# A change to a kernel

A Trainium2 kernel in raw Bass. Each change is traced through the code before it is run; then its result is given, and at the end why.

## The inputs

From the reference program:

~~~python
D_MODEL = 1024
BATCH = 1
SEQ = 256
DEPTH = 1
CHUNK = 64
EPS = 1e-6
LRU_WIDTH = D_MODEL
LRU_HEADS = 8
LRU_HEAD_DIM = LRU_WIDTH // LRU_HEADS
LRU_CONV = 4
LRU_C = 8.0
CONV_WIDTH = D_MODEL
CONV_GROUPS = 8
CONV_K = 3
N_BRANCHES = 2
IN_COLS = 2 * LRU_WIDTH + 3 * CONV_WIDTH + N_BRANCHES * D_MODEL
PEER_HEADS = 8
PEER_NKEYS = 128
PEER_N = PEER_NKEYS * PEER_NKEYS
PEER_DKEY = 256
PEER_HALF = PEER_DKEY // 2
PEER_TOPK = 16
PEER_BLOCK = 128
DEPTH_2 = 2
N_MIXERS = 4
ROPE_THETA = 500000.0
Q_BLOCK = 128
LN_EPS = 1e-5
RMS_EPS = 1e-6
MAX_POS_OFFSET = 4096
DIFF_HEADS = 8
DIFF_HEAD_DIM = 64
FOX_HEADS = 16
FOX_HEAD_DIM = 64
MLA_HEADS = 16
MLA_NOPE = 64
MLA_ROPE = 32
MLA_V = 64
MLA_Q_RANK = 384
MLA_KV_RANK = 256
MOBA_HEADS = 16
MOBA_HEAD_DIM = 64
MOBA_BLOCK = 256
MOBA_TOPK = 3
MOBA_Q_CHUNK = 32
PARTIAL_ROT = 64 // 4
D_FF = 2816
CONV_WIDTH_2 = 3
DEEPNORM_ALPHA = (2 * DEPTH_2) ** 0.25
DEEPNORM_BETA = (8 * DEPTH_2) ** -0.25
_drawn_inputs = setup_inputs
def setup_inputs(seed=0):
    out = dict(first_inputs(seed))
    for name, value in second_inputs(seed + 1).items():
        if name != "x":
            out[name + "_2"] = value
    return out
def setup_inputs(seed=0):
    import zlib
    import numpy as np
    out = dict(_drawn_inputs(seed))
    spreads = {}
    factors = {'b_a': 37.703,
     'b_x': 25.341,
     'diff_lambda_q2_2': 8.0,
     'diff_lambda_k2_2': 8.0,
     'diff_subln_g_2': 86.277,
     'ffn_conv_b_2': 8.0,
     'diff_lambda_q1_2': 64.0,
     'diff_lambda_k1_2': 8.0}
    for name, (base, spread) in spreads.items():
        noise = np.random.default_rng([zlib.crc32(name.encode()), seed]).standard_normal(out[name].shape)
        drawn = base * np.exp(spread * noise) if base else spread * noise
        out[name] = __import__('jax').numpy.asarray(drawn.astype(out[name].dtype))
    for name, factor in factors.items():
        out[name] = (out[name] * factor).astype(out[name].dtype)
    return out
~~~

## The kernel

This version passes the check below. Parts that the changes do not touch are left out, as marked.

~~~python
import math
from contextlib import ExitStack
import numpy as np
import concourse.bass as bass
from concourse import mybir
F32 = mybir.dt.float32
F32R = mybir.dt.float32r
I32 = mybir.dt.int32
U32 = mybir.dt.uint32
ALU = mybir.AluOpType
ACT = mybir.ActivationFunctionType
AX = mybir.AxisListType
SEQ, D = 256, 1024
PARTS = 128
TB = SEQ // PARTS
KC = D // PARTS
HALF = 512
EPS_RMS, EPS_LN = 1e-6, 1e-5
MIX_GROUPS = 7
HEADS, NKEYS = 8, 128
D_FF = 2816
FF_CHUNKS = D_FF // PARTS
# ... lines 23 to 36 left out
GATHERED = 64
ROUTED = PARTS
GROUPS = (SEQ - ROUTED - GATHERED) // 4
PAIRED = GATHERED // 2
LATE_PAIRS = 2
DUMP = 8
BODY = 8
SLOTS = HEADS * 16
ZERO_PARTS = 16
HOLD = 4
FILLERS = 10
ARENA = 32768
class Chain:
    def __init__(self, eng, sem):
        self.eng, self.sem, self.base, self.n = eng, sem, 0, 0
        self.it, self.per = None, 0
    def enter(self, it, per, rounds_before=0):
        self.it, self.per = it, per
        self.start, self.first = self.base + self.n, rounds_before
# ... lines 56 to 58 left out
        self.base, self.n, self.it = self.start + rounds * self.per, 0, None
    def step(self, ins):
        ins.then_inc(self.sem, 1)
        self.n += 1
        return ins
    def wait(self):
        if self.it is None:
            self.eng.wait_ge(self.sem, self.base + self.n)
        else:
            self.eng.wait_ge(self.sem, (self.it - self.first) * self.per + (self.base + self.n))
# ... lines 69 to 77 left out
RING = 4
# ... lines 79 to 85 left out
class Piece:
    def __init__(self, phase, k, it=0, per=0):
        assert per % RING == 0 or isinstance(it, int)
        self.n = (start_of(phase) if phase else 0) + k
        self.it, self.per = it, per
# ... lines 91 to 102 left out
    def held(self):
# ... lines 104 to 114 left out
    def loads(self):
# ... lines 116 to 118 left out
        p.n, p.it, p.per = self.n + k, self.it, self.per
# ... lines 120 to 124 left out
def piece_v(j, it=0):
    return Piece("outer", j, it, BODY)
def piece_gate(l, n, it=0):
    return Piece(f"ffn{l}", 3 * n - 1 if n else 0, it, 12)
def piece_up(l, n, it=0):
    return Piece(f"ffn{l}", 3 * n if n else 1, it, 12)
def piece_out(l, n, it=0):
# ... lines 132 to 140 left out
def build(nc, x, w_mix, w_gate, w_out, w_query, keys, u_tab, v_tab, diff_qk, diff_v, diff_out,
# ... lines 142 to 144 left out
    with ctx:
        def sb(name, shape, dt=F32):
            return ctx.enter_context(nc.sbuf_tensor(name, shape, dt))
        def sem(name):
            return ctx.enter_context(nc.semaphore(name))
        routed = nc.dram_tensor("routed", (PARTS, NKEYS, ROUTED), F32, kind="Internal").ap()
        acts = nc.dram_tensor("acts", (PARTS, NKEYS, GATHERED), F32, kind="Internal").ap()
        raw = sb("raw", [PARTS, RING * D])
        high = sb("high", [PARTS, RING * D], F32R)
        low = sb("low", [PARTS, RING * D], F32R)
        h_tok = sb("h_tok", [PARTS, TB * D])
        with ExitStack() as over_x:
            v_rows = over_x.enter_context(nc.sbuf_tensor("v_rows", [PARTS, 4 * D], F32))
# ... lines 158 to 167 stand in the diff
        ffn_params = spare[:, 0:2 * FF_CHUNKS * 4]
        subln = sb("subln", [PARTS, PARTS])
        stats = sb("stats", [PARTS, 56])
        with ExitStack() as over_arena:
            def over(name, n, dt=F32R):
                return over_arena.enter_context(nc.sbuf_tensor(name, [PARTS, n], dt))
# ... lines 174 to 178 left out
            over("below_low", 256, F32)
            ol = over("o_low", KC * SEQ)
        with ExitStack() as over_arena:
            def over(name, n, dt=F32R):
# ... lines 183 to 189 stand in the diff
        with ExitStack() as over_arena:
            def over(name, n, dt=F32R):
                return over_arena.enter_context(nc.sbuf_tensor(name, [PARTS, n], dt))
            over("below_merged", 4096, F32)
            merged_h, merged_l = (over(f"merged_{part}", KC * SEQ) for part in ("h", "l"))
        arena = sb("arena", [PARTS, ARENA])
        ps = ctx.enter_context(nc.psum_tensor("ps", [PARTS, 8 * HALF], F32))
        def bank(b, lo=0, n=HALF):
            return ps[:, b * HALF + lo:b * HALF + lo + n]
        def by_tile_and_half(b):
            return bank(b).rearrange("p (t h n) -> p t h n", t=TB, h=2)
        def tiles_of(t):
            return t.rearrange("p (t n) -> p t n", t=TB)
        def half_of(b, h, n, it):
            if isinstance(it, int) and it == 0 and n == 0:
                return by_tile_and_half({4: 4, 5: 3}[b])[:, :, h]
            return tiles_of(bank(b, h * SEQ, SEQ))
        def halves(b):
# ... lines 208 to 217 stand in the diff
            where, i = p.held
            return {"late": late_high, "held": held_high}[where][:, i * D + lo:i * D + lo + n]
        def w_low(p, lo=0, n=D):
            if p.held is None:
                return cols(low, p, lo, n)
            where, i = p.held
            return {"late": late_low, "held": held_low}[where][:, i * D + lo:i * D + lo + n]
        def y_parts(n, count):
            if n < count - HOLD:
                return chunk_of(yh, n % 2), chunk_of(yl, n % 2)
            i = n - (count - HOLD)
            return held_y[:, 2 * i * SEQ:(2 * i + 1) * SEQ], held_y[:, (2 * i + 1) * SEQ:(2 * i + 2) * SEQ]
        def part(lo, n):
            return arena[:, lo:lo + n]
        def at(t, start, n):
            return t[:, bass.ds(start, n)]
        def chunk_of(t, k, lo=0, n=SEQ):
            if len(t.shape) == 3:
# ... lines 236 to 244 stand in the diff
            return sum(1 for i in range(p) if groups_until(i))
# ... lines 246 to 252 left out
        def pair_halves(p, t, t_end):
            two = ps[:, (4 + 2 * (p % 2)) * HALF:(6 + 2 * (p % 2)) * HALF]
            return two.rearrange("p (b h t) -> p b t h", b=2, h=2)[:, :, t:t_end]
        def routed_tokens(p, t):
            b = 3 if p < PAIRS - 1 else 4 + 2 * ((p + 1) % 2)
# ... lines 258 to 263 stand in the diff
        perm = consts[:, PERM:PERM + PARTS]
# ... lines 265 to 280 left out
        WINDOWS, WIDE = D + PARTS + GATHERED, PAIRED - 1 + PAIRED
        windows = h_tok[:, WINDOWS:WINDOWS + 4 * WIDE]
        row_homes = [v_rows[:, D * n:D * (n + 1)] for n in range(4)] + [part(18944 + D * n, D) for n in range(2)] + [part(2048 + D * n, D) for n in range(2)]
        def row_home(n, t):
            return row_homes[2 * (n % 2) + t if n < PAIRED - LATE_PAIRS else 4 + 2 * (n - PAIRED + LATE_PAIRS) + t]
        def window(n, t):
            first = WINDOWS + (2 * (n % 2) + t) * WIDE + n
            return h_tok[:, first:first + PAIRED]
        def centres(n):
# ... lines 290 to 296 stand in the diff
        rows = part(20992, 2 * D)
# ... lines 298 to 301 left out
        h_back = part(24320, TB * D)
# ... lines 303 to 317 left out
        qs = part(tk, 4 * SEQ)
        sc = [part(tk + 1024 + 1024 * n, 1024) for n in range(2)]
        rest = part(tk + 3072, 1024)
# ... lines 321 to 369 left out
        slot_loaded, slot_high, slot_low, slot_done = (
            [sem(f"slot_{what}{s}") for s in range(RING)] for what in ("loaded", "high", "low", "done"))
# ... lines 372 to 376 left out
        scattered, sel_turned, sel_ready = sem("scattered"), sem("sel_turned"), sem("sel_ready")
# ... lines 378 to 385 stand in the diff
        routed_loaded = [sem(f"routed_loaded{n}") for n in range(2)]
# ... lines 387 to 389 left out
        turned_high, xc_high, merged_high, coef_high = (
            sem(n) for n in ("turned_high", "xc_high", "merged_high", "coef_high"))
        xc_low, merged_low, coef_low = (sem(n) for n in ("xc_low", "merged_low", "coef_low"))
        dve_steps, act_steps = sem("dve_steps"), sem("act_steps")
        pool_ready, filler_ready = sem("pool_ready"), sem("filler_ready")
        h_ready, sumsq_ready, var_ready, rstd_ready = (sem(n) for n in ("h_ready", "sumsq_ready", "var_ready", "rstd_ready"))
        tile_done = [sem(f"tile_done{b}") for b in range(TB)]
# ... lines 397 to 403 left out
        q_summed = sem("q_summed")
        q_ready, score_done, sc_ready, sc_used = (sem(n) for n in ("q_ready", "score_done", "sc_ready", "sc_used"))
        shifted_ready, exp_ready, chosen_ready = (sem(n) for n in ("shifted_ready", "exp_ready", "chosen_ready"))
        gelu_ready, coef_ready = sem("gelu_ready"), sem("coef_ready")
# ... lines 408 to 410 left out
        for kind, own in (("diff", ("partners_loaded", "rope_done", "osq_ready", "ovar_ready", "orstd_ready")), ("fox", ("o_high",))):
# ... lines 412 to 464 left out
        def ffn_steps(eng, step, chain=None, steps=0):
# ... lines 466 to 473 left out
            for n in range(17, FF_CHUNKS):
                step(n, 0)
        @block.sync
        def _(sp):
# ... lines 478 to 484 stand in the diff
                for g in range(MIX_GROUPS):
                    if opening(c) and g == 2:
                        sp.dma_start(lambdas, lambdas_in.partition_broadcast(PARTS)).then_inc(small_loaded, 16)
                        sp.dma_start(subln[:, :], subln_in.partition_broadcast(PARTS)).then_inc(small_loaded, 16)
                    load(Piece("mix", g, c, 8), pick(w_mix[g], c))
                load(Piece("mix", 7, c, 8), pick(w_gate, c), 2 * PARTS)
            for b in range(TB):
                sp.dma_start(h_tok[:, b * D:b * D + HALF], x[:, b, 0:HALF]).then_inc(x_loaded[b], 16)
            sp.dma_start(params[:, :], params_in).then_inc(params_loaded, 16)
            rounds(sp, KC, mix_round)
            sp.dma_start(keysT, keys).then_inc(keys_loaded, 16)
# ... lines 496 to 507 left out
            def load_routed(m):
                sp.dma_start(routed_parts[m % 2].rearrange("p (j t) -> p j t", j=4), routed[:, 4 * m:4 * m + 4]).then_inc(routed_loaded[m % 2], 16)
            def outer_step(j):
                if j == NKEYS - 9:
                    sp.wait_ge(coef_low, NKEYS - 24)
                    sp.wait_ge(dumped, 16 * NKEYS // DUMP)
                    sp.wait_ge(h_kept, 16)
                    sp.dma_start(h_back, h_saved).then_inc(h_back_loaded, 16)
                if j == NKEYS - 7:
                    sp.dma_start(rope[:, 0:SEQ].bitcast(I32), positions_in.partition_broadcast(PARTS)).then_inc(pos_loaded, 16)
                if j == NKEYS - 6:
                    sp.dma_start(mask, mask_in).then_inc(mask_loaded, 16)
                if j >= NKEYS - 2:
# ... lines 521 to 528 stand in the diff
                    sp.wait_ge(group_done, GROUPS)
                    sp.wait_ge(scattered, 16 * SLOTS)
                    for m in range(2):
                        load_routed(m)
                if j >= 7 and j % 4 == 3:
                    m = (j + 1) // 4
                    if m < NKEYS // 4:
                        sp.wait_ge(coef_ready, j - 3)
# ... lines 537 to 539 left out
            def attention_weights(kind, v_src, qk_src, out_src):
                if kind == "fox":
                    by_head = cols(raw, Piece("fox_f", 0)).rearrange("p (k h) -> p k h", k=KC)
                    from_head = fox_f.rearrange("p (k h) -> p k h", k=KC)
                    p = Piece("fox_f", 0)
                    sp.wait_ge(slot_low[p.slot], p.before)
# ... lines 546 to 553 stand in the diff
                        load(Piece(f"{kind}_qk", n), qk_src[n])
                    elif n < 2 * HEADS + KC:
                        load(Piece(f"{kind}_out", n - 2 * HEADS), out_src[n - 2 * HEADS])
                def partners(n):
                    s = att_sems[0]
                    sp.wait_ge(s["qk_ready"], n + 1)
                    if n >= 1:
                        sp.wait_ge(s["rope_done"], n)
                    for lo in (0, 64):
                        for to, back in ((0, 8), (8, 0)):
                            sp.dma_start(rot[lo + to:lo + to + 8, :], qk[n % 2][lo + back:lo + back + 8, :]).then_inc(s["partners_loaded"], 16)
                for n in range(8):
                    qk_then_out(n)
                if kind == "diff":
                    sp.wait_ge(c_ready, PAIRED)
# ... lines 569 to 577 left out
            def ffn_weights(l):
                def step(n, it):
                    if n < FF_CHUNKS - 1:
                        load(piece_gate(l, n + 1, it), pick(ffn_in[l], it * 8 + (2 * n + 2)))
                        load(piece_up(l, n + 1, it), pick(ffn_in[l], it * 8 + (2 * n + 3)))
                    load(piece_out(l, n, it), pick(ffn_out[l], it * 4 + n))
# ... lines 584 to 675 left out
        def _(a):
# ... lines 677 to 684 left out
            def sum_squares(k, b, centred):
                if k >= 1:
                    a.wait_ge(h_ready, TB * (k - 1) + b + 1)
# ... lines 688 to 691 left out
                a.activation(squares_of_h[:, b * D:(b + 1) * D], h_tok[:, b * D:(b + 1) * D], ACT.Square,
                             bias=bias, accum_out=sumsq[:, b:b + 1]).then_inc(sumsq_ready, 1)
            def norm(k, k_turn, next_pieces, centred=True, gain=None):
# ... lines 695 to 706 stand in the diff
                evacuate_turned(k_turn, (2, 3), gain)
            def take_high(p, n=D):
                a.wait_ge(slot_loaded[p.slot], p.loads)
                if isinstance(p.before, int) and p.n == start_of("fox_f"):
# ... lines 711 to 717 stand in the diff
            def evacuate_turned(k, quarters, gain=None):
                for n in quarters:
                    a.wait_ge(turned, 4 * k + n + 1)
                    if gain is None:
                        ins = a.activation(turned_part(xh, n), bank(4 + n).rearrange("p (c t) -> p c t", c=4), ACT.Copy)
# ... lines 723 to 729 stand in the diff
            a.activation(stats[:, 46:47], stats[:, 47:48], ACT.Square)
            for b in range(TB):
# ... lines 732 to 796 left out
            for c in range(2, KC - 2):
# ... lines 798 to 804 stand in the diff
                if m >= 1:
                    a.wait_ge(dumped, 16 * m)
                a.activation(stage[:, :].rearrange("p (j t) -> p j t", j=DUMP), gathered_acts(m), ACT.Copy).then_inc(staged, 1)
            def dump_acts(m):
                a.wait_ge(staged, m + 1)
                a.dma_start(acts[:, DUMP * m:DUMP * (m + 1)], stage[:, :].rearrange("p (j t) -> p j t", j=DUMP)).then_inc(dumped, 16)
            def dump_last(m):
                a.wait_ge(gelu_ready, EARLY + PAIRS)
                a.dma_start(acts[:, DUMP * m:DUMP * (m + 1)], gathered_acts(m)).then_inc(dumped, 16)
            def gelu_early(k):
                p = piece_u(k)
                a.wait_ge(slot_done[p.slot], p.done)
                a.activation(part(k * SEQ, SEQ), bank(4 + k % 4, 0, SEQ), ACT.Gelu_apprx_tanh).then_inc(gelu_ready, 1)
            for it in range(ROUNDS):
                for q in range(4):
                    p = piece_query(4 * it + q)
                    a.wait_ge(slot_done[p.slot], p.done)
                    if it >= 1:
                        a.wait_ge(score_done, it)
                    if it >= 1 or q >= 2:
                        a.activation(qs[:, q * SEQ:(q + 1) * SEQ], bank(4 + q, 0, SEQ), ACT.Copy).then_inc(q_ready, 1)
                    ahead(p)
                for k in range(it * OF_ROUND, (it + 1) * OF_ROUND):
                    ahead(piece_u(k))
                    if k % DUMP == 1 and k > DUMP:
                        stage_acts(k // DUMP - 1)
                    if k % DUMP == 2 and k > DUMP:
                        dump_acts(k // DUMP - 1)
# ... lines 833 to 844 left out
            def coef_high_part(j, it=0):
                a.wait_ge(coef_ready, it * BODY + (j + 1))
# ... lines 847 to 853 stand in the diff
                    ins = a.activation(one_hot_w[g % 2][u], iota, ACT.Abs, scale=-1.0, bias=of_j[:, t:t + 1])
# ... lines 855 to 864 left out
            for p in range(PAIRS):
                first, second = piece_u(EARLY + 2 * p), piece_u(EARLY + 2 * p + 1)
                ahead(first)
                if p == PAIRS - 1:
                    coef_high_part(0)
                    coef_high_part(1)
                t = SEQ - 4 * groups_until(p)
                ahead(second)
                if p % (DUMP // 2) == 1:
                    stage_acts((EARLY + 2 * p) // DUMP - 1)
                if p % (DUMP // 2) == 2:
# ... lines 876 to 881 left out
                if p == LEAD - 2:
                    a.wait_ge(sel_turned, 1)
                    a.activation(yh[:, 0:2 * PARTS], bank(0, PARTS, 2 * PARTS), ACT.Copy).then_inc(sel_ready, 1)
                    a.activation(weight, bank(0, 0, PARTS), ACT.Copy).then_inc(sel_ready, 1)
# ... lines 886 to 915 left out
            def attention(kind, s, k_turn):
# ... lines 917 to 947 left out
                def exponentials(it, e):
                    a.wait_ge(s["max_ready"], it * 2 + (e + 1))
                    for m in range(4):
                        n = keys_of(m % 2)
                        src = bank(2 * e + m // 2, m % 2 * SEQ, n) if kind == "diff" else sm[:, m * SEQ:m * SEQ + n]
# ... lines 953 to 1037 left out
            def ffn(l):
# ... lines 1039 to 1054 left out
                def step(n, it):
                    if n + 1 < FF_CHUNKS:
                        hidden(n + 1, it, first=(opening(it) and n == 0))
                        ahead(piece_out(l, n, it))
                hidden(0, first=True)
                ffn_steps(a, step)
            attention("diff", att_sems[0], 3)
# ... lines 1062 to 1073 left out
        def _(pe):
# ... lines 1075 to 1088 left out
            def project_in(p, dst, opens=False):
# ... lines 1090 to 1095 left out
                ins.then_inc(slot_done[p.slot], 1)
            def project_in_halves(p, b):
                pe.wait_ge(slot_low[p.slot], p.count)
                for k in range(KC):
                    pe.matmul(bank(b).rearrange("p (h t) -> p h t", h=2), cols(high, p, k * PARTS, PARTS), both[:, k],
                              start=(k == 0), stop=False)
                    ins = pe.matmul(bank(b, 0, SEQ), cols(low, p, k * PARTS, PARTS), chunk_of(xh, k), start=False, stop=(k == KC - 1))
                ins.then_inc(slot_done[p.slot], 1)
            def project_in_quarter(p, b, n, k_turn):
                pe.wait_ge(slot_low[p.slot], p.count)
# ... lines 1106 to 1115 stand in the diff
                project_in_quarter(p[0], 4, 0, k_turn)
                project_in_quarter(p[1], 3, 0, k_turn)
                project_in_quarter(p[0], 4, 1, k_turn)
# ... lines 1119 to 1124 left out
            def project_tile(p, t, src_high, src_low, k, first, last, stop=False):
                pe.wait_ge(slot_low[p.slot], p.count)
                x_low, x_high = (chunk_of(x, k, t * PARTS, PARTS) for x in (src_low, src_high))
                if last:
                    for half in range(2):
                        cs, dst = (half * HALF, HALF), bank(2 * t + half)
                        pe.matmul(dst, x_low, w_high(p, *cs), start=False, stop=False)
                        pe.matmul(dst, x_high, w_low(p, *cs), start=False, stop=False)
                        pe.matmul(dst, x_high, w_high(p, *cs), start=False, stop=True).then_inc(tile_done[t], 1)
                    return
                for half in range(2):
                    pe.matmul(bank(2 * t + half), x_low, w_high(p, half * HALF, HALF), start=first, stop=False)
                for half in range(2):
                    pe.matmul(bank(2 * t + half), x_high, w_low(p, half * HALF, HALF), start=False, stop=False)
                for half in range(2):
                    ins = pe.matmul(bank(2 * t + half), x_high, w_high(p, half * HALF, HALF), start=False, stop=stop)
                return ins
# ... lines 1142 to 1195 left out
            for it in range(ROUNDS):
# ... lines 1197 to 1200 left out
                for k in range(it * OF_ROUND, (it + 1) * OF_ROUND):
# ... lines 1202 to 1206 left out
                    if k % OF_ROUND == 0:
                        if it >= 2:
                            pe.wait_ge(sc_ready, it - 1)
                        for q in range(4):
# ... lines 1211 to 1217 stand in the diff
                if p == LEAD - 1:
# ... lines 1219 to 1229 left out
                for g in range(groups_until(p), groups_until(p + 1)):
# ... lines 1231 to 1237 left out
                                        one_hot_w[g % 2][u], start=True, stop=True)
# ... lines 1239 to 1270 stand in the diff
                    rows_product(after[j])
# ... lines 1272 to 1283 stand in the diff
                for k in range(4):
# ... lines 1285 to 1294 stand in the diff
                    project_tile(p[k], 1, xh, xl, k, k == 0, False).then_inc(slot_done[p[k].slot], 1)
# ... lines 1296 to 1298 left out
            def forget_high(t):
                p = Piece("fox_f", 0)
                pe.wait_ge(slot_high[p.slot], p.count)
                ts = slice(t * PARTS, (t + 1) * PARTS)
                dst = bank(5)[0:32, :].rearrange("p (h t) -> p h t", h=2)[:, :, ts]
# ... lines 1304 to 1342 left out
            def attention(kind, s, k_turn):
# ... lines 1344 to 1360 left out
                def scores(it, e, opened=False):
                    src = (qkr if kind == "diff" else qk)[e]
# ... lines 1363 to 1498 left out
            def ffn(l, k_turn):
# ... lines 1500 to 1506 left out
                def step(n, it):
                    if n + 1 < FF_CHUNKS:
                        if not (opening(it) and n == 0):
                            pe.wait_ge(s["hid_ready"], it * 4 + (l * FF_CHUNKS + n))
                        gate_and_up(n + 1, it)
                    if n < FF_CHUNKS - HOLD:
                        pe.wait_ge(s["hid_low"], it * 4 + (l * FF_CHUNKS + n + 1))
                        project_out(piece_out(l, n, it), *y_parts(n, FF_CHUNKS), 0, first=(opening(it) and n == 0))
                    elif n > FF_CHUNKS - HOLD:
                        held_out(n - 1, 0)
# ... lines 1517 to 1523 left out
            attention("diff", att_sems[0], 3)
# ... lines 1525 to 1528 left out
        def _(v):
            chain = Chain(v, dve_steps)
# ... lines 1531 to 1537 stand in the diff
                    take_low(p.later(RING), n)
            def low_of(dst, src, src_high):
                return v.tensor_tensor(dst, src, src_high.bitcast(F32), ALU.subtract)
            def evacuate_turned(k, quarters, gain=None):
                for n in quarters:
                    v.wait_ge(turned_high, 4 * k + n + 1)
                    if gain is None:
                        ins = low_of(turned_part(xl, n), bank(4 + n).rearrange("p (c t) -> p c t", c=4), turned_part(xh, n))
# ... lines 1546 to 1554 stand in the diff
                link(v.tensor_scalar(z, e, 2.0, None, ALU.add))
                link(v.reciprocal(z, z))
# ... lines 1557 to 1561 left out
                chain.wait()
# ... lines 1563 to 1745 left out
            def add_mixed(b):
                for n in (2 * b, 2 * b + 1):
                    v.wait_ge(tile_done[b], n % 2 + 1)
                    h = h_tok[:, n * HALF:(n + 1) * HALF]
                    ins = v.scalar_tensor_tensor(out=h, in0=bank(n), scalar=0.5, in1=h, op0=ALU.mult, op1=ALU.add)
                ins.then_inc(h_ready, 1)
# ... lines 1752 to 1760 left out
            for c in range(KC - 2, KC):
                ahead(Piece("mix_out", c))
# ... lines 1763 to 1770 stand in the diff
            best4 = best.rearrange("p (m k) -> p m k", m=4)
# ... lines 1772 to 1785 left out
            for it in range(ROUNDS):
# ... lines 1787 to 1867 left out
                chain.wait()
# ... lines 1869 to 1879 left out
            def weigh(j, it=0):
                v.wait_ge(routed_loaded[j // 4 % 2], it * (16 * BODY // 8) + 16 * (j // 8 + 1))
                a = activations_of(j, it)
                v.tensor_tensor(a, a, routed_part(j), ALU.mult).then_inc(coef_ready, 1)
# ... lines 1884 to 1890 stand in the diff
                v.tensor_tensor(one_hot[g % 2].rearrange("p (t i) -> p t i", t=4),
# ... lines 1892 to 1896 left out
            for p in range(PAIRS):
                if p == LEAD - 1:
# ... lines 1899 to 1904 left out
                    chain.wait()
# ... lines 1906 to 1937 left out
            def outer_step(j, it):
# ... lines 1939 to 1941 left out
                    weigh(j + 3, it)
# ... lines 1943 to 1955 stand in the diff
                for n in (2 * b, 2 * b + 1):
                    h = h_tok[:, n * HALF:(n + 1) * HALF]
                    v.scalar_tensor_tensor(out=h, in0=h, scalar=rstd[:, b:b + 1], in1=rows[:, n % 2 * HALF:(n % 2 + 1) * HALF],
# ... lines 1959 to 1970 stand in the diff
            scale_by_rows(1)
# ... lines 1972 to 1986 left out
            def attention(kind, s, k_turn):
# ... lines 1988 to 2024 left out
                def turned_group_low(g):
                    v.wait_ge(turned_high, 4 * k_turn + g + 1)
                    cs = slice(2 * g, 2 * g + 2)
# ... lines 2028 to 2175 left out
                def step(n, it):
                    if n + 1 < FF_CHUNKS:
                        hidden(n + 1, it)
                        ahead(piece_out(l, n, it))
# ... lines 2180 to 2182 left out
            attention("diff", att_sems[0], 3)
# ... lines 2184 to 2222 left out
    for lo, name in ((G1, "norm1_g"), (CA, "conv_a_w"), (CAB, "conv_a_b"), (BA, "b_a"), (BX, "b_x"),
                     (LAM, "lru_lambda"), (CB, "conv_b_w"), (G2, "norm2_g")):
# ... lines 2225 to 2228 left out
    diff, fox = g["diff_w_qkv_2"][0], g["fox_w_in_2"][0]
# ... lines 2230 to 2271 left out
    got = r.results[0]["out"]
    return np.ascontiguousarray(got.transpose(1, 0, 2).reshape(1, SEQ, D))
~~~

## The check

Each version is built for the chip and then run in the instruction-level simulator with its race detector on. The run must end, and the outputs must be finite and agree with the reference within bounds. A version can fail by a data race, a semaphore race, a deadlock, NaN or inf, wrong values, a read of memory that it has not written, or a refusal by the build. The simulator fills memory that was never written with NaN and refuses most reads of bytes that still belong to an earlier tile.

## Change 1, to the kernel above

~~~diff
--- before.py
+++ after.py
@@ -158,10 +158,11 @@
         x_parts = sb("x_parts", [PARTS, 2 * KC * SEQ], F32R)
         both = x_parts[:, :].rearrange("p (k h t) -> p k h t", h=2, k=KC)
         xh, xl = both[:, :, 0], both[:, :, 1]
-        yh = sb("yh", [PARTS, 2 * SEQ], F32R)
         with ExitStack() as over_y:
+            over_y.enter_context(nc.sbuf_tensor("below_stage", [PARTS, 2 * SEQ], F32))
             stage = over_y.enter_context(nc.sbuf_tensor("stage", [PARTS, DUMP * GATHERED], F32))
-        yl = sb("yl", [PARTS, 2 * SEQ], F32R)
+        yy = sb("yy", [PARTS, 4 * SEQ], F32R)
+        yh, yl = yy[:, 0:2 * SEQ], yy[:, 2 * SEQ:]
         consts = sb("consts", [PARTS, NCONST])
         params = sb("params", [PARTS, KC * NP])
         spare = sb("spare", [PARTS, SEQ])
@@ -183,7 +184,7 @@
                 return over_arena.enter_context(nc.sbuf_tensor(name, [PARTS, n], dt))
             over("below_late", 4096, F32)
             late_high, late_low = (over(f"late_{part}", HOLD * D) for part in ("high", "low"))
-            late_raw = over("late_raw", HOLD * D, F32)
+            over("below_held_y", 4096, F32)
             held_y = over("held_y", HOLD * 2 * SEQ)
             over("below_held", 5888, F32)
             held_high, held_low = (over(f"held_{part}", HOLD * D) for part in ("high", "low"))
@@ -208,10 +209,6 @@
             return bank(b).rearrange("p (h t) -> p t h", h=2)
         def cols(t, p, lo=0, n=D):
             return t[:, p.slot * D + lo:p.slot * D + lo + n]
-        def raw_of(p, lo=0, n=D):
-            if p.held is not None and p.held[0] == "late":
-                return late_raw[:, p.held[1] * D + lo:p.held[1] * D + lo + n]
-            return cols(raw, p, lo, n)
         def w_high(p, lo=0, n=D):
             if p.held is None:
                 return cols(high, p, lo, n)
@@ -236,9 +233,25 @@
                 return t[:, k, lo:lo + n]
             return t[:, k * SEQ + lo:k * SEQ + lo + n]
         def activations_of(j, it=0):
-            return at(arena, it * (BODY * SEQ) + j * SEQ, PARTS)
-        def dense_rest(j):
-            return part(j * SEQ + PARTS + GATHERED, SEQ - PARTS - GATHERED)
+            return at(arena, it * (BODY * SEQ) + (j * SEQ + GATHERED), PARTS)
+        def multiplied(j, it=0):
+            return at(arena, it * (BODY * SEQ) + (j * SEQ + GATHERED), SEQ - GATHERED)
+        def rest_parts(j):
+            if j < NKEYS - HOLD:
+                return yy[:, :].rearrange("p (l e n) -> p e l n", l=2, e=2)[:, j % 2, :, PARTS:SEQ - GATHERED]
+            return held_y[:, :].rearrange("p (i l n) -> p i l n", l=2, n=SEQ)[:, j - (NKEYS - HOLD), :, PARTS:SEQ - GATHERED]
+        def tile_columns(t, b):
+            if b == 0:
+                return t[..., GATHERED:GATHERED + PARTS]
+            if len(t.shape) == 2:
+                return t.rearrange("p (q t) -> p q t", t=GATHERED)[:, 0::3]
+            return t.rearrange("p h (q t) -> p h q t", t=GATHERED)[:, :, 0::3]
+        def in_two(t, b):
+            if b == 0:
+                return t
+            if len(t.shape) == 2:
+                return t.rearrange("p (r t) -> p r t", r=2)
+            return t.rearrange("p h (r t) -> p h r t", r=2)
         def groups_until(p):
             return min(GROUPS, max(0, (p - LEAD + 1) * GROUPS // (PAIRS - LEAD - 1)))
         def weighed_until(p):
@@ -258,6 +271,9 @@
             return bank(b, 0, 2 * (SEQ - t)).rearrange("p (b t) -> p b t", b=2)
         def pair_of(p, t, t_end):
             return part((EARLY + 2 * p) * SEQ, 2 * SEQ).rearrange("p (b t) -> p b t", b=2)[:, :, t:t_end]
+        def turned_chunk(t, n, i, gain):
+            chunk = t[:, 4 * (n % 2) + i]
+            return chunk[:, n // 2 * PARTS:(n // 2 + 1) * PARTS] if gain is None else tile_columns(chunk, n // 2)
         def turned_part(t, n):
             return t[:, 4 * (n % 2):4 * (n % 2) + 4, n // 2 * PARTS:(n // 2 + 1) * PARTS]
         ident = consts[:, IDENT:IDENT + PARTS]
@@ -290,7 +306,7 @@
             return windows.rearrange("p (n t c) -> p n t c", n=2, t=2)[:, n % 2, :, PAIRED - 1]
         def of_pair_of_tokens(t, r):
             return t[:, 0:GATHERED].rearrange("p (t r) -> p t r", t=2)[:, :, r]
-        swapped = part(8192, HALF)
+        moved = part(12288, 2 * D)
         zeros = part(17408, D)
         filler = part(8192, HALF)
         tmp = part(18944, TB * D)
@@ -378,8 +394,8 @@
         dumped, index_ready = sem("dumped"), sem("index_ready")
         act_loaded = [sem(f"act_loaded{n}") for n in range(2)]
         row_loaded = [sem(f"row_loaded{n}") for n in range(2)]
-        c_ready, pair_mixed, raw_read = sem("c_ready"), sem("pair_mixed"), sem("raw_read")
-        halves_done, half_copied = sem("halves_done"), sem("half_copied")
+        c_ready, pair_mixed = sem("c_ready"), sem("pair_mixed")
+        moved_ready = sem("moved_ready")
         one_hots_ready, act_hots_ready, distance_ready = (sem(n) for n in ("one_hots_ready", "act_hots_ready", "distance_ready"))
         group_done, group_copied, group_weighed, pair_summed, pair_weighed = (
             sem(n) for n in ("group_done", "group_copied", "group_weighed", "pair_summed", "pair_weighed"))
@@ -478,7 +494,7 @@
             def load(p, src, n=D):
                 if not (isinstance(p.before, int) and p.before == 0):
                     sp.wait_ge(slot_low[p.slot], p.before)
-                sp.dma_start(raw_of(p, 0, n), src).then_inc(slot_loaded[p.slot], 16)
+                sp.dma_start(cols(raw, p, 0, n), src).then_inc(slot_loaded[p.slot], 16)
             def pick(t, i):
                 return t[i] if isinstance(i, int) else t[bass.ds(i, 1)].rearrange("o p n -> (o p) n")
             def mix_round(c):
@@ -521,8 +537,6 @@
                     n = j - (NKEYS - 2)
                     sp.dma_start(fbias[:, 16 * n:16 * n + 16], forget_bias_in.rearrange("h o -> o h").partition_broadcast(PARTS)
                                  ).then_inc(bias_loaded, 16)
-                if 4 <= j < NKEYS - HOLD:
-                    sp.wait_ge(raw_read, j - 3)
                 load(piece_v(j), v_tab[j])
                 if j == 0:
                     sp.wait_ge(sel_turned, 1)
@@ -546,8 +560,6 @@
                     sp.dma_start(by_head[:, :, 0:16], from_head[:, :, 0:16]).then_inc(forget_loaded, 16)
                     sp.dma_start(by_head[:, :, 16:], from_head[:, :, 0:PARTS - 16]).then_inc(slot_loaded[p.slot], 16)
                 for k in range(KC):
-                    if kind == "diff" and k < RING:
-                        sp.wait_ge(raw_read, NKEYS - HOLD - RING + k + 1)
                     load(Piece(f"{kind}_v", k), v_src[k])
                 def qk_then_out(n):
                     if n < 2 * HEADS:
@@ -695,12 +707,16 @@
                 sum_squares(k, 0, centred)
                 for p in next_pieces:
                     take_high(p)
+                if k == 2:
+                    a.wait_ge(pair_mixed, PAIRED)
+                    a.activation(moved[0:GATHERED, D:D + HALF], bank(7)[GATHERED:PARTS, :], ACT.Copy).then_inc(moved_ready, 1)
                 evacuate_turned(k_turn, (0,), gain)
                 if gain is None:
                     evacuate_turned(k_turn, (1,))
                 if k == 2:
-                    a.wait_ge(halves_done, 1)
-                    a.activation(swapped, bank(3), ACT.Copy).then_inc(half_copied, 1)
+                    for half in range(2):
+                        a.wait_ge(tile_done[1], 2 * (k - 1) + half + 1)
+                        a.activation(moved[GATHERED:PARTS, half * HALF:(half + 1) * HALF], bank(2 + half)[0:GATHERED, :], ACT.Copy).then_inc(moved_ready, 1)
                 sum_squares(k, 1, centred)
                 if gain is not None:
                     evacuate_turned(k_turn, (1,), gain)
@@ -711,7 +727,7 @@
                     a.wait_ge(forget_loaded, 16)
                 if p.held is None and not (isinstance(p.before, int) and p.before == 0):
                     a.wait_ge(slot_done[p.slot], p.free)
-                a.activation(w_high(p, 0, n), raw_of(p, 0, n), ACT.Copy).then_inc(slot_high[p.slot], 1)
+                a.activation(w_high(p, 0, n), cols(raw, p, 0, n), ACT.Copy).then_inc(slot_high[p.slot], 1)
             def ahead(p, n=D):
                 if p.n + RING < TOTAL:
                     take_high(p.later(RING), n)
@@ -723,7 +739,7 @@
                     else:
                         for i in range(4):
                             c = 4 * (n % 2) + i
-                            ins = a.activation(turned_part(xh, n)[:, i], bank(4 + n, i * PARTS, PARTS), ACT.Copy,
+                            ins = a.activation(turned_chunk(xh, n, i, gain), in_two(bank(4 + n, i * PARTS, PARTS), n // 2), ACT.Copy,
                                                scale=params[:, c * NP + gain:c * NP + gain + 1])
                     ins.then_inc(turned_high, 1)
             a.wait_ge(pool_ready, 1)
@@ -798,7 +814,7 @@
                 ahead(Piece("mix_out", c))
             norm(1, 1, [piece_query(2), piece_query(3)], False, G2)
             def gathered_acts(m):
-                return arena[:, :].rearrange("p (j t) -> p j t", t=SEQ)[:, DUMP * m:DUMP * (m + 1), PARTS:PARTS + GATHERED]
+                return arena[:, :].rearrange("p (j t) -> p j t", t=SEQ)[:, DUMP * m:DUMP * (m + 1), 0:GATHERED]
             def stage_acts(m):
                 j_end = DUMP * (m + 1)
                 a.wait_ge(gelu_ready, j_end if j_end <= EARLY else EARLY + (j_end - EARLY) // 2)
@@ -847,7 +863,7 @@
                 if 2 <= j < NKEYS - HOLD:
                     p = piece_v(j - 2, it)
                     a.wait_ge(slot_done[p.slot], p.done)
-                a.activation(y_parts(j, NKEYS)[0][:, 0:PARTS], activations_of(j, it), ACT.Copy).then_inc(coef_high, 1)
+                a.activation(y_parts(j, NKEYS)[0][:, 0:SEQ - GATHERED], multiplied(j, it), ACT.Copy).then_inc(coef_high, 1)
             def distance(g):
                 for u in (2, 3):
                     t = first_of(g) + u
@@ -1106,10 +1122,13 @@
                 pe.wait_ge(xT_ready, 4 * k_turn + n + 1)
                 t, first = n // 2, n % 2 * 4
                 dst = by_tile_and_half(b)[:, t]
-                ts = slice(t * PARTS, (t + 1) * PARTS)
+                rotated = k_turn == 1
+                if rotated:
+                    dst = in_two(dst, t)
                 for k in range(first, first + 4):
-                    pe.matmul(dst, cols(high, p, k * PARTS, PARTS), both[:, k, :, ts], start=(k == 0), stop=False)
-                    ins = pe.matmul(dst[:, 0], cols(low, p, k * PARTS, PARTS), both[:, k, 0, ts], start=False, stop=(k == KC - 1))
+                    x = tile_columns(both[:, k], t) if rotated else both[:, k, :, t * PARTS:(t + 1) * PARTS]
+                    pe.matmul(dst, cols(high, p, k * PARTS, PARTS), x, start=(k == 0), stop=False)
+                    ins = pe.matmul(dst[:, 0], cols(low, p, k * PARTS, PARTS), x[:, 0], start=False, stop=(k == KC - 1))
                 if n == 3:
                     ins.then_inc(slot_done[p.slot], 1)
             def two_by_quarters(p, src, norm, k_turn):
@@ -1211,7 +1230,7 @@
                             query_copied(it, q)
                             for t in range(TB):
                                 ins = pe.matmul(bank(2 * (it % 2) + t, q * PARTS, PARTS),
-                                                qs[:, q * SEQ + t * PARTS:q * SEQ + (t + 1) * PARTS],
+                                                tile_columns(qs[:, q * SEQ:(q + 1) * SEQ], t),
                                                 keysT[:, (4 * it + q) * PARTS:(4 * it + q + 1) * PARTS], start=True, stop=True)
                         ins.then_inc(score_done, 1)
             for p in range(PAIRS):
@@ -1239,32 +1258,27 @@
                     ins.then_inc(group_done, 1)
             def rest_product(j):
                 p = piece_v(j)
-                pe.wait_ge(coef_ready, j + 1)
-                pe.wait_ge(slot_loaded[p.slot], p.loads)
-                pe.matmul(bank(2)[GATHERED:PARTS, :], dense_rest(j), raw_of(p, 0, HALF), start=(j == 0), stop=(j == NKEYS - 1))
-                ins = pe.matmul(bank(3)[0:GATHERED, :], dense_rest(j), raw_of(p, HALF, HALF), start=(j == 0), stop=(j == NKEYS - 1))
-                if j < NKEYS - HOLD:
-                    ins.then_inc(raw_read, 1)
+                for half in range(2):
+                    for w in (w_low, w_high):
+                        ins = pe.matmul(bank(2 + half), rest_parts(j), w(p, half * HALF, HALF), start=(j == 0 and w == w_low), stop=(j == NKEYS - 1 and w == w_high))
+                    if j == NKEYS - 1:
+                        ins.then_inc(tile_done[1], 1)
+                if p.held is None:
+                    ins.then_inc(slot_done[p.slot], 1)
             def rows_product(n):
                 pe.wait_ge(c_ready, n + 1)
                 pe.wait_ge(row_loaded[n % 2], 32 * (n // 2 + 1))
                 for t in range(2):
                     for half in range(2):
                         lo = PAIRED * t + GATHERED * half
-                        ins = pe.matmul(bank(2 + half)[lo:lo + PAIRED, :], window(n, t), row_home(n, t)[:, half * HALF:(half + 1) * HALF],
+                        ins = pe.matmul(bank(6 + half)[lo:lo + PAIRED, :], window(n, t), row_home(n, t)[:, half * HALF:(half + 1) * HALF],
                                         start=(n == 0), stop=(n == PAIRED - 1))
-                        if n == PAIRED - 1 and t == 1:
-                            ins.then_inc((tile_done[1], halves_done)[half], 1)
-                if n < PAIRED - 1:
-                    ins.then_inc(pair_mixed, 1)
+                ins.then_inc(pair_mixed, 1)
             after = {8 + 4 * n: n for n in range(PAIRED - LATE_PAIRS - 1)}
             after[NKEYS - HOLD - 1] = PAIRED - LATE_PAIRS - 1
             def outer_step(j):
                 pe.wait_ge(coef_low, j + 1)
-                last = j == NKEYS - 1
-                ins = project_tile(piece_v(j), 0, *y_parts(j, NKEYS), 0, first=(j == 0), last=last)
-                if j < NKEYS - HOLD:
-                    ins.then_inc(slot_done[piece_v(j).slot], 1)
+                project_tile(piece_v(j), 0, *y_parts(j, NKEYS), 0, first=(j == 0), last=(j == NKEYS - 1))
                 if j < NKEYS - HOLD:
                     rest_product(j)
                 if j in after:
@@ -1272,12 +1286,12 @@
             pe.wait_ge(pair_weighed, weighed_until(PAIRS - 1))
             for j in range(NKEYS):
                 outer_step(j)
+            for n in range(PAIRED - LATE_PAIRS, PAIRED):
+                rows_product(n)
             for j in range(NKEYS - HOLD, NKEYS):
                 if j == NKEYS - 1:
                     turn(h_tok, 2, (0, 1))
                 rest_product(j)
-            for n in range(PAIRED - LATE_PAIRS, PAIRED):
-                rows_product(n)
             def values_of_diff():
                 p = [Piece("diff_v", k) for k in range(KC)]
                 pe.wait_ge(xT_ready, 4 * 2 + 1)
@@ -1285,10 +1299,6 @@
                     if k == 3:
                         turn(h_tok, 2, (2,))
                     project_tile(p[k], 0, xh, xl, k, k == 0, False)
-                    if k == 0:
-                        pe.wait_ge(half_copied, 1)
-                        pe.matmul(bank(7)[0:GATHERED, :], ident[:, GATHERED:PARTS], swapped, start=True, stop=True)
-                        pe.matmul(bank(7)[GATHERED:PARTS, :], ident[:, 0:GATHERED], swapped, start=True, stop=True).then_inc(tile_done[1], 1)
                 turn(h_tok, 2, (3,))
                 pe.wait_ge(xT_ready, 4 * 2 + 3)
                 for k in range(4):
@@ -1531,7 +1541,7 @@
             link = chain.link
             def take_low(p, n=D):
                 v.wait_ge(slot_high[p.slot], p.count)
-                v.tensor_tensor(w_low(p, 0, n), raw_of(p, 0, n), w_high(p, 0, n).bitcast(F32), ALU.subtract
+                v.tensor_tensor(w_low(p, 0, n), cols(raw, p, 0, n), w_high(p, 0, n).bitcast(F32), ALU.subtract
                                 ).then_inc(slot_low[p.slot], 1)
             def ahead(p, n=D):
                 if p.n + RING < TOTAL:
@@ -1546,9 +1556,9 @@
                     else:
                         for i in range(4):
                             c = 4 * (n % 2) + i
-                            ins = v.scalar_tensor_tensor(out=turned_part(xl, n)[:, i], in0=bank(4 + n, i * PARTS, PARTS),
+                            ins = v.scalar_tensor_tensor(out=turned_chunk(xl, n, i, gain), in0=in_two(bank(4 + n, i * PARTS, PARTS), n // 2),
                                                          scalar=params[:, c * NP + gain:c * NP + gain + 1],
-                                                         in1=turned_part(xh, n)[:, i].bitcast(F32), op0=ALU.mult, op1=ALU.subtract)
+                                                         in1=turned_chunk(xh, n, i, gain).bitcast(F32), op0=ALU.mult, op1=ALU.subtract)
                     ins.then_inc(xT_ready, 1)
             def log1p_of_exp(dst, e, t, piece=None):
                 z, z2 = t
@@ -1763,8 +1773,11 @@
             for q in range(2):
                 p = piece_query(q)
                 v.wait_ge(slot_done[p.slot], p.done)
-                v.tensor_reduce(tiles_of(qs[:, q * SEQ:(q + 1) * SEQ]), by_tile_and_half((4, 3)[q]).rearrange("p t h n -> p t n h"),
-                                AX.X, ALU.add).then_inc(q_summed, 1)
+                for t in range(TB):
+                    both_halves = by_tile_and_half((4, 3)[q])[:, t]
+                    two = both_halves.rearrange("p h (r t) -> p r t h", r=2) if t else both_halves.rearrange("p h t -> p t h")
+                    ins = v.tensor_reduce(tile_columns(qs[:, q * SEQ:(q + 1) * SEQ], t), two, AX.X, ALU.add)
+                ins.then_inc(q_summed, 1)
                 ahead(p)
             top4 = top1.rearrange("p (m h k) -> p m h k", m=4, h=2)
             idx4 = idxf.rearrange("p (m h k) -> p m h k", m=4, h=2)
@@ -1884,7 +1897,7 @@
             def coef_low_part(j, it=0):
                 v.wait_ge(coef_high, it * BODY + (j + 1))
                 y_high, y_low = y_parts(j, NKEYS)
-                low_of(y_low[:, 0:PARTS], activations_of(j, it), y_high[:, 0:PARTS]).then_inc(coef_low, 1)
+                low_of(y_low[:, 0:SEQ - GATHERED], multiplied(j, it), y_high[:, 0:SEQ - GATHERED]).then_inc(coef_low, 1)
             iota4 = iota.unsqueeze(1).to_broadcast([PARTS, 4, PARTS])
             def one_hots(g):
                 t = first_of(g)
@@ -1943,13 +1956,27 @@
                 if j < NKEYS - 2:
                     ahead(piece_v(j, it))
             outer_steps(v, outer_step)
-            def add_experts(b):
-                for n in (2 * b, 2 * b + 1):
-                    v.wait_ge(tile_done[b], 2 + n % 2 + 1)
-                    if n == 2:
-                        v.wait_ge(halves_done, 1)
+            def add_experts():
+                for n in range(2):
+                    v.wait_ge(tile_done[0], 2 + n + 1)
                     cs = slice(n * HALF, (n + 1) * HALF)
-                    ins = v.tensor_tensor(h_tok[:, cs], h_back[:, cs], bank(7 if n == 3 else n), ALU.add)
+                    ins = v.tensor_tensor(h_tok[:, cs], h_back[:, cs], bank(n), ALU.add)
+                ins.then_inc(h_ready, 1)
+            fetched, rest = slice(0, GATHERED), slice(GATHERED, PARTS)
+            def add_fetched():
+                v.wait_ge(pair_mixed, PAIRED)
+                v.tensor_tensor(h_tok[fetched, D:D + HALF], h_back[fetched, D:D + HALF], bank(6)[fetched], ALU.add)
+                v.wait_ge(moved_ready, 1)
+                v.tensor_tensor(h_tok[fetched, D + HALF:], h_back[fetched, D + HALF:], moved[fetched, D:D + HALF], ALU.add)
+            def add_rest():
+                for half in range(2):
+                    cs = slice(half * HALF, (half + 1) * HALF)
+                    h = h_tok[rest, D + half * HALF:D + (half + 1) * HALF]
+                    v.wait_ge(tile_done[1], 2 + half + 1)
+                    chain.step(v.tensor_tensor(h, h_back[rest, D + half * HALF:D + (half + 1) * HALF], bank(2 + half)[rest], ALU.add))
+                    v.wait_ge(moved_ready, 2 + half)
+                    chain.wait()
+                    ins = v.tensor_tensor(h, h, moved[rest, cs], ALU.add)
                 ins.then_inc(h_ready, 1)
             def scale_by_rows(b):
                 v.wait_ge(rstd_ready, TB * 2 + b + 1)
@@ -1959,12 +1986,13 @@
                                            op0=ALU.mult, op1=ALU.mult).then_inc(normed, 1)
             v.wait_ge(h_back_loaded, 16)
             v.wait_ge(rows_loaded, 16)
-            add_experts(0)
+            add_experts()
             ahead(piece_v(NKEYS - 2))
             variance(2, 0, EPS_RMS)
             scale_by_rows(0)
+            add_fetched()
             evacuate_turned(2, (0,))
-            add_experts(1)
+            add_rest()
             ahead(piece_v(NKEYS - 1))
             variance(2, 1, EPS_RMS)
             evacuate_turned(2, (1,))
~~~

### Trace

1. The diff in order.
   - Allocation: `yh` and `yl` become slices of `yy` (1024 columns), and `below_stage` (512) holds `stage` over the second half.
   - Arena: `late_raw` becomes padding `below_held_y`. `raw_of` goes.
   - Columns: `activations_of` starts at 64. `multiplied` covers 64..255. `rest_parts`, `tile_columns`, `in_two` and `turned_chunk` are new.
   - `swapped` becomes `moved = part(12288, 2 * D)`. `raw_read`, `halves_done` and `half_copied` go, and `moved_ready` comes.
   - SP: loads go to `raw`, without the `raw_read` waits.
   - ACT: `norm` copies banks 7, 2 and 3 into `moved`. Evacuation with gain is permuted, `gathered_acts` is 0..63, and `coef_high` writes 192 columns.
   - PE: `project_in_quarter` and the scores use permuted columns. `rest_product` uses split weights over full banks 2 and 3, `rows_product` uses banks 6 and 7, and the late rows move up. The swap matmuls go.
   - DVE: the query sums, `coef_low` and the expert additions change.

2. Allocation. Old order: `yh` 512, then `stage` and `yl` at one base. New order: 512 of padding puts `stage` over `yy[:, 512:1024]`, which is `yl`. The bytes are unchanged. In the arena, 4096+4096+4096 = 12288, then 4096 of padding, so `held_y` stays at 16384 and `held_high` at 16384+2048+5888 = 24320. `moved` covers 12288..14335, clear of `late_low` (8192..12287), `held_y`, `rows` (20992) and `h_back` (24320).

3. Column map. `tile_columns(t, 1)` takes blocks 0 and 3 of four, so tile 1 tokens 0..63 go to 0..63 and tokens 64..127 to 192..255. Tile 0 goes to 64..191. `in_two` views 128 bank columns as 2 by 64, so the shapes agree. In a quarter with t=1, `dst` is [128,2,2,64] and so is `x`; `dst[:, 0]` and `x[:, 0]` are [128,2,64]. Scores return tile 1 tokens to partitions 0..127 in their old order. The query reduction takes [p,2,64,2] to [p,2,64]. These agree.

4. Is the permutation confined to turn 1? `evacuate_turned` applies it whenever `gain` is given, while PE applies it for `k_turn == 1`. The printed call is `norm(1, 1, ..., False, G2)`. `G1` exists in `params`, but the code that applies it for turn 0 is left out. If it called this helper, the sequence convolution would see permuted tokens. The printed lines do not show such a call, so this stays a risk and not a finding.

5. `rest_parts`. For j=0, `yy` viewed (l e n) gives `yh` columns 128..191 at l=0 and `yl` columns 128..191 at l=1, which is 128 stationary columns. For j=1 both start 256 later. For j=124 `held_y` (i l n) with i=0 matches `y_parts`: high at 0, low at 256. `multiplied` has 192 columns, so 128..191 are the rest tokens. Output partitions 0..63 hold high times (w_low+w_high), and 64..127 hold low times the same. One start at j=0 with `w_low` clears each whole bank, and every later matmul accumulates. The stop is at j=127 with `w_high`.

6. Slots. `outer_step(j)` waits `coef_low >= j+1`, and `project_tile` waits `slot_low`, which covers both weight parts and both y parts. `slot_done` now follows the rest product. ACT's write of y for j waits for `slot_done` of j-2, so y for j=5 follows both products of 3. For j=124..127, `outer_step` has already waited on `slot_low` before the deferred rest product. Late pieces load into the ring's `raw`; each next load waits for `slot_low`, and `take_low` is the last reader of raw after `take_high`. No PE read of raw remains, so dropping `raw_read` closes.

7. Does ACT read rest columns before they are weighted? `coef_high_part(0)` and `(1)` run on ACT at `p == PAIRS - 1`, waiting only for `coef_ready`. PE used to be the reader, behind `pair_weighed` and `coef_ready`. `weighed_until(PAIRS - 1)` leaves out the last pair, so the old rest products of 126 and 127 had to be ordered by another VectorE increment, `coef_ready` or `coef_low`. That fits pair weighting ahead of `weigh` on VectorE. `groups_until(PAIRS - 2)` is already 16, so the group matmuls end before the last pair. The lines that weigh the groups are left out; the ordering for j=0 and 1 cannot be confirmed or refuted.

8. Does writing y columns 128..191 early strike the selection copy in `yh[:, 0:256]` or `stage`? `stage` already overlapped the 128 columns written before. The second selection block's last reader is in lines left out. SP's first routed load waits `group_done >= GROUPS`, and `weigh` waits for that load, so `coef_ready` follows every group matmul. Group matmul readers are therefore closed.

9. Banks 6 and 7. `rows_product` writes bank 6 at partitions 0..63 and bank 7 at 64..127, each block in its own 32-partition quadrant, with a start at n=0 only. The Trainium skill's PSUM page makes the clearing per bank and quadrant, so the four groups stay apart. The first trip is j=8 behind `coef_low >= 9`, which ACT and VectorE reach only after their pair loops, so their pair reads there are over. Besides the reads of these sums, nothing printed uses 6 or 7 until `turn(..., (2,))`.

10. End of the outer phase. PE: `tile_done[0]` reaches 4, rows 30 and 31 bring `pair_mixed` to 32, rests 124..126 follow, then turns 0 and 1 in banks 4 and 5, then rest 127 raises `tile_done[1]` to 3 and 4.
   - VectorE: `add_experts` waits 3 and 4 and raises `h_ready` to 3, then normalises tile 0, which lets the turns run.
   - ACT: squares of tile 0, `pair_mixed >= 32`, bank 7 copied, `moved_ready` 1. After quarters 0 and 1 it waits `tile_done[1]` 3 and 4, giving `moved_ready` 2 and 3.
   - VectorE: `add_fetched` needs 1, `add_rest` needs 2 and 3, and `h_ready` becomes 4, which ACT's tile 1 squares need.
   No cycle appears.

11. Accesses there. The windows lie in `h_tok` 1216..1467; `add_fetched` overwrites them only after `pair_mixed >= 32`, and `add_rest` comes later still. The in-place second addition has `chain.step` and `chain.wait` between, as the VectorE page demands for same-engine read-after-write. ACT reads bank 2 at partitions 0..63 while VectorE reads 64..127. The PSUM page says collision is per bank and quadrant, and different quadrants ran clean. Bank 3 behaves alike. Operands start at 0 or 64, two SBUF inputs share a quadrant, and no addition has two PSUM inputs.

12. Reuse. Turn 2 in bank 6 and turn 3 in bank 7 need the normalised tile 1, which follows VectorE's `pair_mixed` and `moved_ready` waits. Diff values for tile 1 write banks 2 and 3 after `xT_ready >= 11`, behind `add_rest` and therefore behind ACT's copies. Every byte of `moved` read is written: 0..63 at D..D+511 and 64..127 at 0..1023. Sums: fetched half 0 from bank 6, half 1 through `moved`; rest is the low row block plus the moved high block.

13. Weighing. No printed line gives a certain fault. Two risks rest on lines left out: the gain path of turn 0, which would give wrong values, and the group weighting ahead of ACT's early read, which would be a race. The riskiest new access is that ACT read of rest columns; `a.wait_ge(coef_ready, ...)` is the line that appears to close it. The forecast is a pass with moderate confidence.

Verdict before the run: it passes the check (chance of passing: 69 in 100).

### Result

The version was refused by the build.

~~~text
AssertionError: matmul: the stationary operand (lhsT) lowers to [[32768, 128], [192, 2], [1, 64]], which must be a [K, M] pattern with exactly one free dimension (got 3 dims including the partition dim); slice or rearrange lhsT so its free dims merge (the compiler back end: "RHS AP can only have one free dimension")
  line 2298, in kernel: build(nc, *args, h_saved, out)
  line 1089, in build: @block.tensor
  line 1232, in _: ins = pe.matmul(bank(2 * (it % 2) + t, q * PARTS, PARTS),
~~~

## Trying a fix

The message refuses the stationary operand of the score matmul: [192, 2] and [1, 64] are two free dims, from `tile_columns(..., 1)` taking blocks 0 and 3, 3*64 apart; 32768 is ARENA. The change put that view in place of one 128-column slice. Two 64-column matmuls into partitions 0..63 and 64..127 keep token order and touch only PE. `rest_parts` has the same slip: high and low blocks lie 512 or 256 columns apart. Columns 192..255 of each high chunk are free, so placing the low rest there makes 128..255 one run. Also, `fetched, rest = ...` makes `rest` local throughout the VectorE function, hiding `rest = part(tk + 3072, 1024)`, likely used in left-out VectorE lines; it is renamed.

~~~diff
--- before.py
+++ after.py
@@ -238,7 +238,5 @@
             return at(arena, it * (BODY * SEQ) + (j * SEQ + GATHERED), SEQ - GATHERED)
         def rest_parts(j):
-            if j < NKEYS - HOLD:
-                return yy[:, :].rearrange("p (l e n) -> p e l n", l=2, e=2)[:, j % 2, :, PARTS:SEQ - GATHERED]
-            return held_y[:, :].rearrange("p (i l n) -> p i l n", l=2, n=SEQ)[:, j - (NKEYS - HOLD), :, PARTS:SEQ - GATHERED]
+            return y_parts(j, NKEYS)[0][:, PARTS:SEQ]
         def tile_columns(t, b):
             if b == 0:
@@ -1230,7 +1228,8 @@
                             query_copied(it, q)
                             for t in range(TB):
-                                ins = pe.matmul(bank(2 * (it % 2) + t, q * PARTS, PARTS),
-                                                tile_columns(qs[:, q * SEQ:(q + 1) * SEQ], t),
-                                                keysT[:, (4 * it + q) * PARTS:(4 * it + q + 1) * PARTS], start=True, stop=True)
+                                for to, col, wide in ((0, GATHERED, PARTS),) if t == 0 else ((0, 0, GATHERED), (GATHERED, SEQ - GATHERED, GATHERED)):
+                                    ins = pe.matmul(bank(2 * (it % 2) + t, q * PARTS, PARTS)[to:to + wide, :],
+                                                    qs[:, q * SEQ + col:q * SEQ + col + wide],
+                                                    keysT[:, (4 * it + q) * PARTS:(4 * it + q + 1) * PARTS], start=True, stop=True)
                         ins.then_inc(score_done, 1)
             for p in range(PAIRS):
@@ -1898,5 +1897,7 @@
                 v.wait_ge(coef_high, it * BODY + (j + 1))
                 y_high, y_low = y_parts(j, NKEYS)
-                low_of(y_low[:, 0:SEQ - GATHERED], multiplied(j, it), y_high[:, 0:SEQ - GATHERED]).then_inc(coef_low, 1)
+                low_of(y_low[:, 0:PARTS], activations_of(j, it), y_high[:, 0:PARTS])
+                low_of(y_high[:, SEQ - GATHERED:SEQ], at(arena, it * (BODY * SEQ) + (j * SEQ + SEQ - GATHERED), GATHERED),
+                       y_high[:, PARTS:SEQ - GATHERED]).then_inc(coef_low, 1)
             iota4 = iota.unsqueeze(1).to_broadcast([PARTS, 4, PARTS])
             def one_hots(g):
@@ -1963,5 +1964,5 @@
                     ins = v.tensor_tensor(h_tok[:, cs], h_back[:, cs], bank(n), ALU.add)
                 ins.then_inc(h_ready, 1)
-            fetched, rest = slice(0, GATHERED), slice(GATHERED, PARTS)
+            fetched, unfetched = slice(0, GATHERED), slice(GATHERED, PARTS)
             def add_fetched():
                 v.wait_ge(pair_mixed, PAIRED)
@@ -1972,10 +1973,10 @@
                 for half in range(2):
                     cs = slice(half * HALF, (half + 1) * HALF)
-                    h = h_tok[rest, D + half * HALF:D + (half + 1) * HALF]
+                    h = h_tok[unfetched, D + half * HALF:D + (half + 1) * HALF]
                     v.wait_ge(tile_done[1], 2 + half + 1)
-                    chain.step(v.tensor_tensor(h, h_back[rest, D + half * HALF:D + (half + 1) * HALF], bank(2 + half)[rest], ALU.add))
+                    chain.step(v.tensor_tensor(h, h_back[unfetched, D + half * HALF:D + (half + 1) * HALF], bank(2 + half)[unfetched], ALU.add))
                     v.wait_ge(moved_ready, 2 + half)
                     chain.wait()
-                    ins = v.tensor_tensor(h, h, moved[rest, cs], ALU.add)
+                    ins = v.tensor_tensor(h, h, moved[unfetched, cs], ALU.add)
                 ins.then_inc(h_ready, 1)
             def scale_by_rows(b):
~~~

Both stationary operands become single runs, and output rows keep their meaning. VectorE's write to high columns 192..255 follows `coef_high`, hence `slot_done` of two steps earlier, and its last instruction carries `coef_low`. Increment counts and allocations stay the same. Risks: something left out may still use `yh` columns 448..511 at j=1, and the unconfirmed weighting order before ACT's early rest read, or the gain path of turn 0, could show once the build succeeds. Chance of passing: 66 in 100.

The patched version passed the check.

The passing check confirms that the patched version builds and computes within bounds; it was not run on a chip. The patch cures the refused pattern, keeps the change and adds matmuls and VectorE subtractions. No run tested the `rest_parts` hunk or the rename alone, and the rename rests on a guess at left-out lines. The `slot_done` order stated in the try, and in general form in step 6, holds only under `if 2 <= j < NKEYS - HOLD`, so not for j = 0, 1 or 124..127.

## Why change 1 failed

Outside the DoubleRow modes, a matmul's stationary operand may have one free dimension behind its partition dimension, so runs that do not merge into a single step and count are refused. The rule comes from the message. Before the change, `qs[:, q * SEQ + t * PARTS:q * SEQ + (t + 1) * PARTS]` and `dense_rest(j)` were each one contiguous run. The moving operands kept several free dimensions, and the build accepted them in `project_in_quarter`.

On a chip. The build refuses this version, so no program exists and nothing reaches a chip.

The trace in hindsight. Step 3 went wrong. It worked out `tile_columns` for b=1 as 0..63 and 192..255, then checked the scores only for which token lands on which partition and ended "These agree". It never wrote the pattern as steps and counts, nor asked whether lhsT may have two free dimensions. The swapped line shows it: a contiguous slice gave way to a view with `[:, 0::3]`.

Step 5 repeated the miss. It counted "128 stationary columns" in `rest_parts` without asking whether the two runs merge. Step 13's "No printed line gives a certain fault" is therefore false.

No step visited `fetched, rest = slice(0, GATHERED), slice(GATHERED, PARTS)`. An earlier use of `rest` in the VectorE function, likely in lines left out, would have failed the build. That was never run, since the tensor block failed first. The patched version has `unfetched` instead.

To carry over. When a change replaces a matmul's lhsT slice by a rearranged or stepped view (outside the DoubleRow modes), write its free dimensions as step and count, and check that they merge into one; a correct column count and token order do not show that.
